# A change to a kernel

A Trainium2 kernel in raw Bass. Each change is traced through the code before it is run; then its result is given, and at the end why.

## The inputs

From the reference program:

~~~python
D_MODEL = 1024
BATCH = 1
SEQ = 512
DEPTH = 2
N_MIXERS = 2
EPS = 1e-6
POOL_WINDOWS = (2, 4, 8, 16)
N_POOL_GROUPS = len(POOL_WINDOWS)
POOL_GROUP_DIM = D_MODEL // N_POOL_GROUPS
HEAD_DIM = 64
N_HEADS = D_MODEL // HEAD_DIM
D_ATTN = N_HEADS * HEAD_DIM
ATTN_PATTERNS = ((128, 1), (512, 4), (2048, 16))
N_ATTN_GROUPS = len(ATTN_PATTERNS)
HEAD_GROUPS = tuple(N_HEADS // N_ATTN_GROUPS + (1 if g < N_HEADS % N_ATTN_GROUPS else 0) for g in range(N_ATTN_GROUPS))
ROPE_THETA = 10000.0
D_FF = -(-8 * D_MODEL // (3 * 256)) * 256
N_POOL_LAYERS = (DEPTH + 1) // 2
N_ATTN_LAYERS = DEPTH // 2
NEG_INF = -1e30
MIX_WIDTH = D_MODEL
SGU_CHUNK = 128
SGU_WIDTH = MIX_WIDTH // 2
SGU_GROUPS = 4
SGU_GROUP_DIM = SGU_WIDTH // SGU_GROUPS
ATT_WIDTH = MIX_WIDTH - SGU_WIDTH
ATT_HEAD_DIM = 64
ATT_HEADS = ATT_WIDTH // ATT_HEAD_DIM
IDX_HEADS = 4
IDX_HEAD_DIM = 64
TOPK_MAX = 256
ROPE_THETA_2 = 500000.0
ROPE_FRACTION = 4
D_FF_2 = 2816
Q_BLOCK = 128
RMS_EPS = 1e-6
def setup_inputs(seed=0):
    out = dict(first_inputs(seed))
    for name, value in second_inputs(seed + 1).items():
        if name != "x":
            out[name + "_2"] = value
    return out
def setup_inputs(seed=0):
    import zlib
    import numpy as np
    out = dict(_drawn_inputs(seed))
    spreads = {}
    factors = {'ada_b_2': 3.999,
     'norm_ffn1_2': 8.0,
     'norm_mix_2': 6.584,
     'sgu_b_2': 8.0,
     'norm_ffn2_2': 8.0,
     'final_norm_2': 2.73}
    for name, (base, spread) in spreads.items():
        noise = np.random.default_rng([zlib.crc32(name.encode()), seed]).standard_normal(out[name].shape)
        drawn = base * np.exp(spread * noise) if base else spread * noise
        out[name] = __import__('jax').numpy.asarray(drawn.astype(out[name].dtype))
    for name, factor in factors.items():
        out[name] = (out[name] * factor).astype(out[name].dtype)
    return out
~~~

## The kernel

This version passes the check below. Parts that the changes do not touch are left out, as marked.

~~~python
from contextlib import ExitStack
import numpy as np
import concourse.bass as bass
from concourse import mybir
P = 128
S = 512
D = 1024
KC = D // P
NB = S // P
DFF = 2816
NF = DFF // P
HD = 64
# ... lines 13 to 16 left out
RAW = 4
SPL = 2
POOL_LO = (10, 23)
BLOCKED = (2, 3, 4, 5)
F32 = mybir.dt.float32
FR = mybir.dt.float32r
# ... lines 23 to 25 left out
AX_X = mybir.AxisListType.X
POOL_WINDOWS = (2, 4, 8, 16)
HEAD_GROUPS = ((0, 6), (6, 11), (11, 16))
TOPK = 128
SGU_GROUPS = 4
IDX_HEADS = 4
# ... lines 32 to 38 left out
for _name, _n in (("norm_mix", 16), ("norm_ffn", 16), ("norm_final", 8), ("pool_scale", 8), ("c", 8),
                  ("f1", 16), ("mix2", 16), ("f2", 16), ("final2", 8)):
    VEC_ROWS[_name] = _at
    _at += _n
N_VEC = _at
# ... lines 44 to 64 stand in the diff
    masks = np.zeros((4, P, TRI[NB]), np.float32)
    bias = [np.where(rule, 0.0, NEG).astype(np.float32) for rule in rules]
    masks[0, :, 0:P], masks[0, :, P:3 * P] = bias[0][0:P, 0:P], bias[0][P:2 * P, 0:2 * P]
# ... lines 68 to 70 left out
    t = np.arange(16)
    ratio = np.stack([w / np.minimum(t + 1, w) for w in POOL_WINDOWS]).astype(np.float32)
    small = np.zeros((P, 83), np.float32)
    small[:, :64] = ratio.reshape(1, 64)
# ... lines 75 to 81 stand in the diff
    for lo, hi in HEAD_GROUPS:
        small[:, 67 + lo:67 + hi] = len(HEAD_GROUPS) / (hi - lo)
    return squares, rope, masks, small
def two_pi_parts():
    left, parts = 2.0 * np.pi, []
    for bits in (9, 9, 9):
        e = np.floor(np.log2(left))
        step = 2.0 ** (e - bits + 1)
# ... lines 90 to 94 left out
def program(nc, x, norm_mix, norm_ffn, norm_final, pool_w_in, pool_w_group, pool_scale, pool_w_out,
# ... lines 96 to 98 left out
    with ExitStack() as ctx:
# ... lines 100 to 102 left out
        def place(name, shape, dt=F32, at=None):
            size = int(np.prod(shape[1:])) * 4
            if at is None:
                at = cursor[0]
                cursor[0] += (size + 31) // 32 * 32
                assert cursor[0] <= arena_at + 212480, (name, cursor[0] - arena_at)
            return nc.alloc_sbuf_tensor_at(name, shape, dt, offset=at)
        xT = place("xT", [P, KC, S])
        h_hi = place("h_hi", [P, KC, S], FR)
        h_lo = place("h_lo", [P, KC, S], FR)
        raw = place("raw", [P, RAW, SLAB])
        w_hi = place("w_hi", [P, SPL, SLAB], FR)
        w_lo = place("w_lo", [P, SPL, SLAB], FR)
        ada_at = cursor[0]
        ada_w = place("ada_w", [P, 2, 4, 512])
        ada_acc = place("ada_acc", [P, 512])
# ... lines 119 to 125 stand in the diff
        work_at = cursor[0]
        work = place("work", [P, 4, S])
        vec = place("vec", [P, N_VEC])
# ... lines 129 to 135 stand in the diff
        scratch1 = place("scratch1", [P, 1])
        ada_cols = place("ada_cols", [P, S // 32])
        shift_sums = place("shift_sums", [P, 2, 2, 4])
# ... lines 139 to 146 stand in the diff
        act_hi = place("act_hi", [P, NF, S], FR, at=reg + NF * S * 4)
        act_f = place("act_f", [P, NF, S], at=reg)
        h_f = place("h_f", [P, KC, S], at=reg + 6 * S * 4)
# ... lines 150 to 167 left out
        uP = place("uP", [P, 8, 16 + S], at=ada_at)
        row_squares = place("row_squares", [P, NB, D], at=reg + 8 * S * 4 + NF * S * 4)
        p_hi = place("p_hi", [P, 8, S], FR, at=reg + 8 * S * 4)
        p_lo = place("p_lo", [P, 8, S], FR, at=reg + 8 * S * 4 + NF * S * 4)
# ... lines 172 to 180 stand in the diff
                "PTl": place("probsT_lo", [P, 3, S], FR, at=ada_at + 5 * S * 4)}
        def head_layout(prefix, n, more):
            got = layout(prefix, [("qTh", [P, n, S], FR), ("qTl", [P, n, S], FR), ("kTh", [P, n, S], FR),
                                  ("kTl", [P, n, S], FR)] + more)
            got["oT"] = place(prefix + "oT", [P, n, S], at=reg)
            got["fine"] = place(prefix + "fine", [P, 8, NB, 16], at=reg + 2 * n * S * 4)
            got["cTh"] = place(prefix + "cTh", [P, S], FR, at=reg + 3 * n * S * 4)
# ... lines 188 to 213 left out
        bank = [ctx.enter_context(nc.psum_tensor(f"bank{i}", [P, S], F32)) for i in range(8)]
        def sem(name):
            return ctx.enter_context(nc.semaphore(name))
# ... lines 217 to 219 left out
        s_xin = [sem(f"x_{half}_columns_loaded") for half in ("first", "last")]
# ... lines 221 to 224 left out
        s_used = sem("slab_used_by_pe")
# ... lines 226 to 235 left out
        s_actT = sem("tile_out_by_act")
# ... lines 237 to 250 left out
        s_ones = sem("ones_ready")
# ... lines 252 to 255 left out
        s_phaseld = sem("mix_tables_loaded")
        s_pos = sem("positions_loaded")
# ... lines 258 to 263 stand in the diff
        s_wi = sem("index_weights_ready")
        s_iwT = sem("index_weights_staged")
# ... lines 266 to 327 left out
        ROTATED = ("q", "k", "iq", "ik")
        A1_GROUPS = [(2, [(kind, 2 * j), (kind, 2 * j + 1)]) for kind in ("q", "k", "v") for j in range(4)]
        A2_GROUPS = [(2, [("iq", 0), ("iq", 1)]), (1, [("ik", 0)])]
        for kind in ("q", "k", "va", "u", "v"):
# ... lines 332 to 379 left out
        OUT_BANK = {"pool_out": 4, "out0": 0, "out1": 0, "out2": 0}
# ... lines 381 to 403 left out
        DILATED = HEAD_GROUPS[0][1]
# ... lines 405 to 420 left out
        AT0, DT0, a, d = {}, {}, 0, 0
# ... lines 422 to 430 left out
        FILL, at = {}, 2
# ... lines 432 to 444 left out
        def ring_bank(kind, n):
            return bank[2 + RING_AT[kind, n] % 2]
# ... lines 447 to 452 stand in the diff
            def load(r, src, i=0, shape=None, wait=True):
                if r >= RAW and wait:
# ... lines 455 to 460 left out
                dst = raw[:, r % RAW, :].rearrange("p (k c) -> p k c", c=shape)
                return sp.dma_start(dst, src).then_inc(s_load[r % RAW], 16)
# ... lines 463 to 511 left out
            for layer in range(2):
# ... lines 513 to 520 left out
                dst = raw[:, nk % RAW, :].rearrange("p (k c) -> p k c", c=P)
                ikw = kview(w)[:, :, OFF_IK:OFF_IK + HD]
                sp.dma_start(dst[:, :, 0:HD], ikw).then_inc(s_load[nk % RAW], 16)
                sp.dma_start(dst[:, :, HD:HD + IDX_HEADS], kview(w)[:, :, OFF_IW:OFF_IW + IDX_HEADS]).then_inc(s_ik2, 16)
                sp.dma_start(dst[:, :, HD + IDX_HEADS:P], ikw[:, :, IDX_HEADS:HD]).then_inc(s_ik2, 16)
# ... lines 526 to 540 left out
        def _(pool):
# ... lines 542 to 552 left out
            def mix_tables(m):
                pool.wait_ge(s_used, N0[f"proj{m}"])
                if m == 0:
                    pool.wait_ge(s_adastep, 8 * ADA_GATE_UP[1])
                    pool.dma_start(a1["cos"][:], rope_c.rearrange("p (n s) -> p n s", s=S)).then_inc(s_phaseld, 16)
# ... lines 558 to 565 left out
                pool.dma_start(a2["bbc"][:].rearrange("p g t -> p (g t)"),
                               sgu_b_2[l].rearrange("g t -> (g t)")[None, :].to_broadcast([P, 4 * P]))\
                    .then_inc(s_phaseld, 16)
            def positions(m):
                pool.wait_ge(s_used, N0[f"ffn{2 * m}"] + 74)
# ... lines 571 to 579 stand in the diff
                    nc.gpsimd.tensor_tensor(w_lo[:, n % SPL, :], raw_slab(n), w_hi[:, n % SPL, :].bitcast(F32),
                                            ALU.subtract).then_inc(s_lo, 1)
            for l in range(2):
                pool.dma_start(brows[0:N_MOD * KC, l, :],
                               ada_b_2[l].rearrange("(k p) -> k p", p=P)).then_inc(s_vecs2, 16)
            for name, v in (("norm_final", norm_final), ("final2", final_norm_2)):
                r = VEC_ROWS[name]
                pool.dma_start(vrows[r:r + KC, :], v.rearrange("(k p) -> k p", p=P)).then_inc(s_vecs2, 16)
# ... lines 588 to 593 stand in the diff
            pool.wait_ge(s_used, N0["ffn2"] + 74)
# ... lines 595 to 607 stand in the diff
        @block.scalar
        def _(act):
            steps = [0]
            def link(ins):
                steps[0] += 1
                ins.then_inc(s_act, 1)
                act.wait_ge(s_act, steps[0])
            def split_hi(nb, i=0):
# ... lines 616 to 622 left out
                if nb >= SPL:
                    act.wait_ge(s_used, nb - SPL + 1 + 4 * i)
                nc.scalar.activation(w_hi[:, nb % SPL, :], raw_slab(nb), ACT.Copy).then_inc(s_hi, 1)
# ... lines 626 to 648 left out
            def deviation(q):
# ... lines 650 to 652 left out
                nc.scalar.activation(sd4[:, 0, :], bank[7][:, 0:NB], ACT.Sqrt, bias=small[:, 65:66]).then_inc(s_sd, 1)
# ... lines 654 to 656 left out
            def first_deviation():
                nc.scalar.activation(sd4[:, 0, :], sd4[:, 3, :], ACT.Sqrt, bias=small[:, 65:66]).then_inc(s_sd, 1)
# ... lines 659 to 700 left out
            def blocked_ffn(f):
# ... lines 702 to 719 left out
                def sum_hi(x):
# ... lines 721 to 724 left out
                    for k in range(4):
                        add = shift_sums[:, l, which, k:k + 1] if x == 0 else mod[:, shift + 4 + k:shift + 5 + k]
# ... lines 727 to 838 left out
            def project(m, groups, bufs):
                nb, at = N0[f"proj{m}"], AT0[f"proj{m}"]
                n, tile, staged = nb, 0, 0
                rotated = 0
# ... lines 843 to 849 left out
                turning = []
                for g, (slabs, tiles) in enumerate(groups + [(0, [])]):
# ... lines 852 to 855 left out
                    for j in range(slabs):
# ... lines 857 to 865 left out
                        if m and slot - 1 in SGU_AT:
                            for head in SGU_AT[slot - 1]:
                                act.wait_ge(s_sgu, 4 * (m - 1) + head + 1)
                                nc.scalar.activation(bufs["sgu_hi"][:, head, :], work[:, head, :], ACT.Copy).then_inc(s_hhi, 1)
                        if m and slot == 20:
                            nc.scalar.activation(scratch1[:], small[:, 65:66], ACT.Exp)
                        if m == 0 and g == 0 and j == 0:
                            deviation(2)
                    n += slabs
# ... lines 875 to 881 stand in the diff
                    for kind, idx in turning:
                        if kind == "v" and m == 0:
                            if idx < V_EARLY:
                                act.wait_ge(s_vn, idx + 1)
# ... lines 886 to 902 stand in the diff
                        if kind == "ik":
                            nc.scalar.activation(bufs["ikTh"][HD:P, 0, :], bufs["rot"][0:HD, rotated % 2, :], ACT.Copy)
                            nc.scalar.activation(bufs["ikTh"][0:HD, 0, :], bufs["rot"][0:HD, rotated % 2, :], ACT.Copy)\
                                .then_inc(s_roth, 1)
                        elif m == 0 and 2 * idx >= DILATED:
                            nc.scalar.activation(classes(bufs[kind + "Th"][:, idx, :]), by_class(bufs["rot"][:, rotated % 2, :]),
                                                 ACT.Copy).then_inc(s_roth, 1)
# ... lines 910 to 913 left out
                    turning = [t for t in tiles if t[0] in ROTATED or t[0] == "v" or (m and t[0] == "va")]
                    for kind, idx in tiles:
                        if m == 0 and kind == "v":
                            continue
                        act.wait_ge(s_used, n)
                        src = bank[2 * (g % 2) + idx % 2][:]
                        if kind == "u":
                            nc.scalar.activation(bufs["uT"][:, idx, :], src, ACT.Gelu).then_inc(s_actT, 1)
                            continue
                        if staged >= 2:
                            act.wait_ge(s_post, PO0[m] + staged - 1)
                        if kind in ROTATED:
# ... lines 926 to 932 stand in the diff
                        staged += 1
            def mix(m):
# ... lines 935 to 937 left out
                def probs_hi(u):
# ... lines 939 to 942 left out
                    nc.scalar.activation(b_["PTh"][:, u % 3, 0:n], ring_bank("probs", u)[:, 0:n], ACT.Copy).then_inc(s_pth, 1)
# ... lines 944 to 950 left out
                def scaled_hi(b):
                    act.wait_ge(s_on, ON0[m] + 2 * b + 2)
                    nc.scalar.activation(h_hi[:, 4:8, b * P:(b + 1) * P], work[:, b % 2, :].rearrange("p (n q) -> p n q", q=P),
                                         ACT.Copy).then_inc(s_hhi, 1)
# ... lines 955 to 982 left out
                repeat_coefs(NB - 1)
                o_out(nh - 1)
# ... lines 985 to 991 stand in the diff
                def probs_hi(s):
                    h, at, _ = A0[s]
# ... lines 994 to 997 left out
                    nc.scalar.activation(b_["PTh"][:, h % 2, at * P:at * P + n], bank[2 + s % 2][:, 0:n], ACT.Copy).then_inc(s_pth, 1)
                def o_out(h):
                    act.wait_ge(s_pv, h + 1)
                    dst = b_["oT"][HD * (h % 2):HD * (h % 2) + HD, h // 2, :]
                    src = bank[4 + h % 2][0:HD, :]
                    if h >= DILATED:
                        dst, src = dst.rearrange("p (j r) -> p j r", r=4), src.rearrange("p (r j) -> p j r", r=4)
                    nc.scalar.activation(dst, src, ACT.Copy).then_inc(s_o, 1)
# ... lines 1006 to 1031 left out
                nc.scalar.activation(b_["sumsT"][0:20, :], bank[7][0:20, :], ACT.Copy).then_inc(s_sumA, 1)
# ... lines 1033 to 1036 left out
                for n in range(nh // 2 + 2):
                    if n < nh // 2:
                        repeat_coefs(n)
                    if n >= 2:
                        c = n - 2
                        act.wait_ge(s_on, c + 2)
                        nc.scalar.activation(a1["out_hi"][:, c, :], work[:, c % 2, :], ACT.Copy).then_inc(s_hhi, 1)
            act.dma_start(squares[:], squares_c.rearrange("p (n c) -> p n c", c=P)).then_inc(s_const, 16)
            act.dma_start(small[:], small_c).then_inc(s_const, 16)
# ... lines 1046 to 1124 left out
        def _(dve):
            steps = [0]
            V = nc.vector
            def link(ins):
                steps[0] += 1
                ins.then_inc(s_dve, 1)
                dve.wait_ge(s_dve, steps[0])
# ... lines 1132 to 1150 left out
            def rstd_columns(q):
                inv = sd4[:, 1, :]
                if q == 5:
                    first = sd4[:, 3, :]
# ... lines 1155 to 1198 left out
            def blocked_ffn(f):
# ... lines 1200 to 1228 left out
                def sum_lo(x):
# ... lines 1230 to 1233 left out
                    for k in range(4):
                        dve.wait_ge(s_shi, 10 * o + 4 * x + k + 1)
                        add = shift_sums[:, l, which, k:k + 1] if x == 0 else mod[:, shift + 4 + k:shift + 5 + k]
                        V.scalar_tensor_tensor(out=s_tile[:, x, 1, k, :], in0=sum_f[:, x, k, :], scalar=add,
                                               in1=s_tile[:, x, 0, k, :].bitcast(F32), op0=ALU.add, op1=ALU.subtract).then_inc(s_slo, 1)
                def body(p, i, last=False):
# ... lines 1240 to 1242 left out
                    def add(at, src, j, copied):
# ... lines 1244 to 1307 left out
            def ffn(f, q_next, gate):
# ... lines 1309 to 1327 left out
                def ada_out(done, src, i=0):
                    dve.wait_ge(s_adamm, done + 1 + i)
                    for r in range(4):
                        rows = slice(32 * r, 32 * r + 32)
# ... lines 1332 to 1458 left out
            def out_phase(name, q_next, gate):
                nb, dt = N0[name], DT0[name]
                for j in range(4):
# ... lines 1462 to 1464 left out
                    for c in (2 * j, 2 * j + 1):
                        dve.wait_ge(s_used, nb + 2 * j + 2)
# ... lines 1467 to 1473 left out
            def rope_tables(m, step):
                pi = float(np.float32(3.1415925))
                r, ang, t, pos = (side["ang"][:, j, :] for j in range(4))
# ... lines 1477 to 1488 left out
                src = ang
                for part in two_pi_parts():
                    link(V.scalar_tensor_tensor(out=r, in0=t, scalar=-part, in1=src, op0=ALU.mult, op1=ALU.add))
                    src = r
                if quarter:
# ... lines 1494 to 1499 stand in the diff
                pending = []
                dve.wait_ge(s_phaseld, PHASE_LD[m])
                def scaled_values(tiles, masks=0):
# ... lines 1503 to 1514 stand in the diff
                    for n, (_, idx) in enumerate(tiles):
                        if idx < V_EARLY:
                            dve.wait_ge(s_vh, idx + 1)
                            ins = V.tensor_tensor(value_lo(idx), bufs["vN"][:, idx % 2, :], bufs["vh"][:, idx, :].bitcast(F32),
                                                  ALU.subtract).then_inc(s_post, 1)
                        else:
                            dve.wait_ge(s_vn, idx + 1)
                            dve.sem_inc(s_post, 1)
                def posts(tiles):
                    if m == 0 and tiles and tiles[0][0] == "v":
# ... lines 1525 to 1534 stand in the diff
                                            bufs["vNh"][:, :, v].bitcast(F32), ALU.subtract).then_inc(s_post, 1)
                            continue
                        if kind == "va":
                            continue
# ... lines 1539 to 1549 stand in the diff
                            V.tensor_tensor(bufs["ikTl"][0:HD, 0, :], rot[0:HD, :], bufs["ikTh"][0:HD, 0, :].bitcast(F32),
                                            ALU.subtract).then_inc(s_post, 1)
                        elif m == 0 and 2 * idx >= DILATED:
                            V.tensor_tensor(classes(bufs[kind + "Tl"][:, idx, :]), by_class(rot),
                                            classes(bufs[kind + "Th"][:, idx, :].bitcast(F32)), ALU.subtract).then_inc(s_post, 1)
                        else:
                            V.tensor_tensor(bufs[kind + "Tl"][:, idx, :], rot, bufs[kind + "Th"][:, idx, :].bitcast(F32),
                                            ALU.subtract).then_inc(s_post, 1)
                def take_rotated(g, tiles, first):
# ... lines 1559 to 1576 stand in the diff
                        w = bufs["score"][:, TRI[b]:TRI[b + 1]]
                        dve.wait_ge(s_relu, y + 1)
                        if x == 0:
# ... lines 1580 to 1583 left out
                        V.scalar_tensor_tensor(out=w, in0=work[:, x % 2, 0:(b + 1) * P], scalar=bufs["wi"][:, b, h:h + 1],
                                               in1=bufs["causal"][:, TRI[b]:TRI[b + 1]] if h == 0 else w,
                                               op0=ALU.mult, op1=ALU.add).then_inc(s_idx, 1)
                for g, (slabs, tiles) in enumerate(groups):
                    for j in range(slabs):
# ... lines 1589 to 1598 left out
                                ins = V.tensor_tensor(bufs["cos"][:, table, :], bufs["cos"][:, table, :], bank[6][:], ALU.mult)
# ... lines 1600 to 1615 left out
                        if m and slot == 22:
                            dve.wait_ge(s_lo, nb + POOL_LO[1])
# ... lines 1618 to 1626 left out
                    if m and g == 6:
                        dve.wait_ge(s_wtr, m)
                        V.tensor_tensor(bufs["wT"][:], bank[7][:].rearrange("p (g t) -> p g t", t=P),
                                        upper.unsqueeze(1).to_broadcast([P, 4, P]), ALU.mult).then_inc(s_wT, 1)
# ... lines 1631 to 1651 left out
            def sgu(m, bufs, g):
                dve.wait_ge(s_sgumm, 4 * (m - 1) + g + 1)
                dve.wait_ge(s_actT, AT0[f"proj{m}"] + TILE_U + g + 1)
                dst = work[:, g, :]
# ... lines 1656 to 1766 left out
            def dilated_attention():
# ... lines 1768 to 1777 left out
                def o_out(h):
                    dve.wait_ge(s_pv, h + 1)
                    V.tensor_copy(bufs["oT"][0:HD, h // 2, :].rearrange("p (j r) -> p j r", r=4),
                                  bank[4][0:HD, :].rearrange("p (r j) -> p j r", r=4)).then_inc(s_ov, 1)
# ... lines 1782 to 1807 left out
                V.tensor_tensor(F[:, 0], least.to_broadcast([P, NB, 16]), nmx, ALU.subtract).then_inc(s_aw, 1)
# ... lines 1809 to 1824 left out
                for n in range(nh // 2 + 1):
# ... lines 1826 to 1834 left out
                    if n:
                        c = n - 1
                        dve.wait_ge(s_hhi, base + c + 1)
                        V.tensor_tensor(a1["out_lo"][:, c, :], work[:, (n - 1) % 2, :], a1["out_hi"][:, c, :].bitcast(F32),
# ... lines 1839 to 1852 stand in the diff
                V.tensor_copy(xT[:, k, :], bank[X_BANKS[k % 4]][:]).then_inc(s_x, 1)
                if k == 2:
# ... lines 1855 to 1872 left out
            def window(j, n):
                g, c, t = 3 - j, 6 - 2 * j + n, 2 * j + n
                dve.wait_ge(s_actT, t + 1)
                if t:
                    dve.wait_ge(s_win, t)
                for step in range(g + 1):
                    sh, dst = 2 ** step, winA[:, step % 2, :]
# ... lines 1880 to 1885 left out
                V.scalar_tensor_tensor(out=pP[:, n, :], in0=src, scalar=1.0 / POOL_WINDOWS[g], in1=uP[:, c, 16:16 + S],
                                       op0=ALU.mult, op1=ALU.subtract).then_inc(s_win, 1)
            def pool_lo(j, n):
                c = 6 - 2 * j + n
                dve.wait_ge(s_phi, 2 * j + n + 1)
                V.tensor_tensor(p_lo[:, c, :], pP[:, n, :], p_hi[:, c, :].bitcast(F32), ALU.subtract).then_inc(s_plo, 1)
            for j in range(4):
                dve.wait_ge(s_used, nb + 2 * j + 2)
                for n, c in enumerate((6 - 2 * j, 7 - 2 * j)):
                    V.tensor_tensor(uP[:, c, 16:16 + S], bank[2 * (j % 2) + n][:], rstd_all[:], ALU.mult).then_inc(s_actT, 1)
# ... lines 1896 to 1905 left out
            for j in range(2):
                split_lo(nb + j + 2)
                for n, c in enumerate(range(4 - 4 * j, 8 - 4 * j)):
                    dve.wait_ge(s_ahi, 4 * j + n + 1)
                    r = VEC_ROWS["pool_scale"] + c
                    V.scalar_tensor_tensor(out=act_lo[:, c ^ 4, :], in0=bank[c][:], scalar=vec[:, r:r + 1],
                                           in1=act_hi[:, c ^ 4, :].bitcast(F32), op0=ALU.mult, op1=ALU.subtract).then_inc(s_alo, 1)
# ... lines 1913 to 1936 left out
            V.tensor_tensor(token_sums[:, 2 * NB:3 * NB], token_sums[:, 0:NB], token_sums[:, NB:2 * NB], ALU.add).then_inc(s_ratio, 1)
# ... lines 1938 to 1944 left out
        def _(pe):
            T = nc.tensor
# ... lines 1947 to 1956 left out
            def first_pair(nb, banks, mh, ml, hi_ready, lo_ready, between=None):
                def both(k, parts):
                    hi, lo = slab(nb + k // 4, 256)
                    for c in range(2):
                        at = slice(c * P, (c + 1) * P)
                        dst, wh, wl = bank[banks[c]][:], hi[:, k % 4, at], lo[:, k % 4, at]
# ... lines 1963 to 1965 left out
                        else:
                            ins = T.matmul(dst, wh, ml[:, k, :], start=False, stop=k == KC - 1)
                            if k % 4 == 3 and c == 1:
                                ins.then_inc(s_used, 1)
# ... lines 1970 to 1980 left out
            def half_pair(nb, half, banks, mh, ml, ready=None, i=0, midway=None):
# ... lines 1982 to 1992 left out
                    ins = mm3(bank[banks[c]][:], hi[:, j, c * P:(c + 1) * P], lo[:, j, c * P:(c + 1) * P],
                              mh[:, k, :], ml[:, k, :], k == 0, k == KC - 1)
# ... lines 1995 to 2001 stand in the diff
                if q == 2:
                    sums.append((q, sumsq[:], sq[:, 0, :], NB, [slice(r, S, 4) for r in range(4)]))
                if q == 4:
                    sums.append((5, work[:, 0, :], work[:, 1, :], NB, blocks))
                for n, total, _, at, tokens in sums:
# ... lines 2007 to 2034 left out
            def blocked_ffn(f, hname):
# ... lines 2036 to 2043 left out
                def product(p, j, i):
                    m, e, b = n + 4 + 7 * p + j, 30 * o + 3 * p, p + 1
                    one = bank[(1 + p) % 2]
                    dst = (one, bank[2], one, bank[3], one, bank[2], one)[j]
# ... lines 2048 to 2084 left out
            def ffn(f, hname):
# ... lines 2086 to 2124 left out
                def down(half, kk, i=0, loop=False, signal=False, step=2):
# ... lines 2126 to 2130 left out
                    for c in range(4):
                        if f < 2 and half == 0 and kk == 0 and c == 3:
                            pe.wait_ge(s_mod, ADA_DOWN[f][0])
                        for j in range(2):
# ... lines 2135 to 2139 left out
                            dst = bank[(4 if half == 0 else 0) + c][:].rearrange("p (o s) -> p o s", o=1)
# ... lines 2141 to 2144 left out
                    ins.then_inc(s_used, 1)
# ... lines 2146 to 2178 left out
            def out_phase(name, mh, ml, ready, free, between=None):
# ... lines 2180 to 2182 left out
                for j in range(4):
                    if j >= 2:
                        pe.wait_ge(s_x, free_x[name] + 2 * (j - 1))
                    first = OUT_BANK[name] + 2 * (j % 2)
                    if j == 0 and between is not None:
                        first_pair(nb, (first, first + 1), mh, ml, H0["attn0"], H0["attn0"], between)
                    else:
                        pair(nb + 2 * j, (first, first + 1), mh, ml, ready if j == 0 else None)
            free_x = {"pool_out": 8, "out0": 24, "out1": 56, "out2": 80}
# ... lines 2192 to 2222 stand in the diff
                    if x0 == 0:
                        pe.wait_ge(s_post, PO0[m] + 3)
# ... lines 2225 to 2227 left out
                    q, k = slice(b * P, (b + 1) * P), slice(0, (b + 1) * P)
# ... lines 2229 to 2234 left out
                for g, (slabs, tiles) in enumerate(groups):
                    if g >= 2:
                        pe.wait_ge(s_actT, at + counts[g - 2])
                        pe.wait_ge(s_dveT2, RO0[m] + turned[g - 2])
# ... lines 2239 to 2253 left out
                    else:
# ... lines 2255 to 2259 left out
                        ins.then_inc(s_used, 1)
# ... lines 2261 to 2271 left out
                    if m and g == 2:
                        pe.wait_ge(s_iwT, m)
                        rows = slice(HD, HD + IDX_HEADS)
# ... lines 2275 to 2417 left out
            def dilated_attention():
                nh, bufs, n_steps = 16, a1, len(A0)
                pe.wait_ge(s_actT, AT0["out0"])
                def values(h):
# ... lines 2422 to 2432 left out
                    for k in (0, 2, 1, 3):
                        v = slice(k * P + HD * (h % 2), k * P + HD * (h % 2) + HD)
                        if h < DILATED:
                            dst, pt, fresh = slice(k * P, min(k + 2, NB) * P), slice(2 * k * P, min(2 * k + 2, 7) * P), k == 0
                        else:
                            dst, pt, fresh = slice(k * P, (k + 1) * P), slice(k * P, (k + 1) * P), True
# ... lines 2439 to 2575 left out
~~~

## The check

Each version is built for the chip and then run in the instruction-level simulator with its race detector on. The run must end, and the outputs must be finite and agree with the reference within bounds. A version can fail by a data race, a semaphore race, a deadlock, NaN or inf, wrong values, a read of memory that it has not written, or a refusal by the build. The simulator fills memory that was never written with NaN and refuses most reads of bytes that still belong to an earlier tile. The race detector takes semaphore waits and drains, with what follows from them, as order. Queue order serves between TensorE's matmuls and transposes, except in the row-tile case below; on another engine it does not order a compute instruction's write after an earlier compute instruction's read, whatever the distance. It also counts as data races, when nothing orders them, two engines on one PSUM bank and 32-partition quadrant, reads included; two matmuls from different row tiles of one tiling mode into one bank and quadrant; and two Pool instructions in which different Q7 cores both read or both write the same 16 partitions, the cores being counted from each operand's start partition. A wait on an engine's compute instruction covers its earlier compute instructions. Most reads of SBUF or PSUM bytes last written under another tensor's name are refused, padding included.

## Change 1, to the kernel above

~~~diff
--- before.py
+++ after.py
@@ -44,21 +44,14 @@
 TRI = [64 * b * (b + 1) for b in range(NB + 1)]
 def constants():
     ident = np.eye(P, dtype=np.float32)
-    half_turn = np.zeros((P, P), np.float32)
-    part_turn = np.zeros((P, P), np.float32)
-    for h in (0, HD):
-        for d in range(HD // 2):
-            half_turn[h + d + HD // 2, h + d] = -1.0
-            half_turn[h + d, h + d + HD // 2] = 1.0
-        for d in range(HD // 8):
-            part_turn[h + d + HD // 8, h + d] = -1.0
-            part_turn[h + d, h + d + HD // 8] = 1.0
+    quarters = np.tile(np.eye(32, dtype=np.float32), (4, 4))
     upper = np.triu(np.ones((P, P), np.float32))
-    squares = np.concatenate([ident, half_turn, part_turn, upper], 1)
+    squares = np.concatenate([ident, quarters, upper], 1)
     f1 = (1.0 / (np.float32(10000.0) ** (np.arange(0, HD, 2, dtype=np.float32) / np.float32(HD)))).astype(np.float32)
     ang = (np.arange(S, dtype=np.float32)[None, :] * f1[:, None]).astype(np.float32)
     ang = np.tile(ang, (4, 1)).astype(np.float64)
-    rope = np.concatenate([np.cos(ang), np.sin(ang)], 1).astype(np.float32)
+    sign = np.where(np.arange(P) % HD < HD // 2, -1.0, 1.0)[:, None]
+    rope = np.concatenate([np.cos(ang), sign * np.sin(ang)], 1).astype(np.float32)
     q = np.arange(S)[:, None]
     k = np.arange(S)[None, :]
     rules = [(q >= k) & (q - k <= 128), (q >= k) & ((q - k) % 4 == 0), (q >= k) & ((q - k) % 16 == 0), q >= k]
@@ -75,7 +68,7 @@
     rot = HD // 4
     f2 = np.float32(500000.0) ** (-np.arange(0, rot, 2, dtype=np.float32) / np.float32(rot))
     for h in (0, HD):
-        small[h:h + rot // 2, 64] = f2
+        small[h:h + rot // 2, 64] = -f2
         small[h + rot // 2:h + rot, 64] = f2
     small[:, 65] = EPS
     small[:, 66] = 1.0
@@ -119,7 +112,7 @@
         sumsq = place("sumsq", [P, S])
         sq_at = cursor[0]
         sq = place("sq", [P, 2, S])
-        turn_hi = place("turn_hi", [P, 2, P], FR)
+        warm = place("warm", [P, 2 * P], FR)
         ones_r = place("ones_r", [P, P], FR)
         sd4 = place("sd4", [P, 4, NB])
         sd_turned = place("sd_turned", [P, 2, NB])
@@ -129,7 +122,7 @@
         adab = place("adab", [P, 2 * N_MOD * KC])
         mod = place("mod", [P, 2 * N_MOD * KC])
         coefs = place("coefs", [P, 2, 5, KC])
-        squares = place("squares", [P, 4, P])
+        squares = place("squares", [P, 3, P])
         small = place("small", [P, 83])
         ones = place("ones", [P, 1])
         cact = place("cact", [P, KC])
@@ -139,8 +132,7 @@
         reg = arena_at + (cursor[0] - arena_at + 1023) // 1024 * 1024
         REG_END = reg + 2 * NF * S * 4
         assert REG_END <= arena_at + 212480, REG_END - arena_at
-        ident, upper = squares[:, 0, :], squares[:, 3, :]
-        quarter_sum = squares[:, 1, :]
+        ident, quarter_sum, upper = (squares[:, n, :] for n in range(3))
         ada_turned = place("ada_turned", [P, S // 32, 32], at=sq_at)
         rstd_all = sumsq
         act_lo = place("act_lo", [P, NF, S], FR, at=reg)
@@ -172,9 +164,9 @@
         winA = place("winA", [P, 2, 16 + S], at=reg + 17 * S * 4)
         pP = place("pP", [P, 2, S], at=reg + 19 * S * 4 + 256)
         BF = mybir.dt.bfloat16
-        side = {"st_hi": place("st_hi", [P, 2, S], FR, at=ada_at), "st_lo": place("st_lo", [P, 2, S], FR, at=ada_at + 2 * S * 4),
+        side = {"st": place("st", [P, 2, S], at=ada_at), "swap": place("swap", [P, 2, S], at=ada_at + 2 * S * 4),
                 "st_v": place("st_v", [P, 2, S], at=ada_at), "ang": place("ang", [P, 4, S], at=ada_at),
-                "rot": place("rot", [P, 2, S], at=ada_at + 4 * S * 4), "turned": place("turned", [P, S], at=ada_at + 6 * S * 4),
+                "rot": place("rot", [P, 2, S], at=ada_at + 4 * S * 4),
                 "cos": place("cos", [P, 2, S], at=ada_at + 7 * S * 4),
                 "P": place("probs", [P, 2, S], at=ada_at),
                 "PTh": place("probsT_hi", [P, 3, S], FR, at=ada_at + 2 * S * 4),
@@ -258,6 +250,7 @@
         s_dveT2 = sem("staged_tile_out_by_dve")
         s_rot = sem("rotated_tile_ready")
         s_roth = sem("rotated_hi_ready")
+        s_swap = [sem(f"tile_with_halves_swapped_in_slot{j}") for j in range(2)]
         s_postmm = sem("post_mm_done")
         s_post = sem("post_done")
         s_iw = sem("index_weights_mm")
@@ -447,6 +440,9 @@
         INDEX_SLOTS = (7, 9, 11)
         PO0 = [0, 24, 24 + 19]
         RO0 = [0, 16, 16 + 11]
+        TO0 = [0, 8, 16]
+        def swap_count(m, i):
+            return 64 * (((0, 8, 14), (0, 8, 13))[i % 2][m] + i // 2 + 1)
         block = ctx.enter_context(nc.Block())
         @block.sync
         def _(sp):
@@ -571,9 +567,17 @@
                 if m == 1:
                     pool.wait_ge(s_adastep, 8 * ADA_DOWN[3][0])
                 pool.dma_start(side["ang"][:, 3, :].bitcast(I32), positions_2[0:1, :].to_broadcast([P, S])).then_inc(s_pos, 16)
-            def project_lo(m):
+            def swap_halves(m, i):
+                rows = HD // 2 if m == 0 else HD // 8
+                pool.wait_ge(s_actT, AT0[f"proj{m}"] + i + 1)
+                if i >= 2:
+                    pool.wait_ge(s_rot, RO0[m] + i - 1)
+                for h in (0, HD):
+                    for to, src in ((h, h + rows), (h + rows, h)):
+                        pool.dma_start(side["swap"][to:to + rows, i % 2, :], side["st"][src:src + rows, i % 2, :]).then_inc(s_swap[i % 2], 16)
+            def project_lo(m, slabs):
                 nb = N0[f"proj{m}"]
-                for n in range(nb + POOL_LO[0], nb + POOL_LO[1]):
+                for n in range(nb + slabs[0], nb + slabs[1]):
                     pool.wait_ge(s_hi, n + 1)
                     if n == nb + POOL_LO[0]:
                         pool.wait_ge(s_lo, n)
@@ -588,6 +592,8 @@
             pool.wait_ge(s_win, 8)
             ada_loads(0, ADA_GATE_UP[1])
             mix_tables(0)
+            for i in range(16):
+                swap_halves(0, i)
             pool.wait_ge(s_pv, ATT[1]["p0"])
             ada_loads(ADA_GATE_UP[1], ADA_UNITS)
             ada_loads(ADA_UNITS, ADA_DOWN[2][0])
@@ -595,13 +601,23 @@
             ada_loads(ADA_DOWN[2][0], ADA_DOWN[3][0])
             positions(1)
             mix_tables(1)
-            project_lo(1)
+            for i in range(9):
+                swap_halves(1, i)
+            project_lo(1, (POOL_LO[0], POOL_LO[0] + 3))
+            for i in (9, 10):
+                swap_halves(1, i)
+            project_lo(1, (POOL_LO[0] + 3, POOL_LO[1]))
             pool.wait_ge(s_pv, ATT[2]["p0"])
             pool.wait_ge(s_used, N0["ffn3"] + 74)
             ada_loads(ADA_DOWN[3][0], 2 * ADA_UNITS)
             positions(2)
             mix_tables(2)
-            project_lo(2)
+            for i in range(9):
+                swap_halves(2, i)
+            project_lo(2, (POOL_LO[0], POOL_LO[0] + 3))
+            for i in (9, 10):
+                swap_halves(2, i)
+            project_lo(2, (POOL_LO[0] + 3, POOL_LO[1]))
             pool.wait_ge(s_alo, ACT0[5] + NF)
             pool.dma_start(final_gain, final_norm_2[None, :].to_broadcast([P, D])).then_inc(s_gain, 16)
         PHASE_LD = [64, 64 + 64, 64 + 128]
@@ -875,7 +891,10 @@
                     if m == 0 and tiles and tiles[0][0] == "v":
                         for _, idx in tiles:
                             act.wait_ge(s_used, n)
-                            act.wait_ge(s_postmm, staged - 1)
+                            if idx < 2:
+                                act.wait_ge(s_swap[staged % 2], swap_count(0, staged - 2))
+                            else:
+                                act.wait_ge(s_postmm, idx - 1)
                             nc.scalar.activation(bufs["st_v"][:, staged % 2, :], bank[2 * (g % 2) + idx % 2][:], ACT.Copy)\
                                 .then_inc(s_actT, 1)
                             staged += 1
@@ -886,17 +905,17 @@
                                 nc.scalar.activation(bufs["vh"][:, idx, :], bufs["vN"][:, idx % 2, :], ACT.Copy).then_inc(s_vh, 1)
                             continue
                         if kind == "v":
-                            aux = bank[4 + (staged - len(turning) + turning.index((kind, idx))) % 2]
-                            act.wait_ge(s_postmm, PO0[m] + staged - len(turning) + turning.index((kind, idx)) + 1)
+                            aux = bank[4 + idx % 2]
+                            act.wait_ge(s_postmm, TO0[m] + 4 + idx + 1)
                             nc.scalar.activation(bufs["vNh"][:, :, idx * P:(idx + 1) * P], aux[:].rearrange("p (b d) -> p b d", d=P),
                                                  ACT.Copy).then_inc(s_vh, 1)
                             continue
                         if kind == "va":
                             j = PO0[m] + staged - len(turning) + turning.index((kind, idx))
-                            act.wait_ge(s_postmm, j + 1)
+                            act.wait_ge(s_postmm, TO0[m] + idx + 1)
                             act.wait_ge(s_post, j)
                             nc.scalar.activation(bufs["vaN"][:, :, idx * P:(idx + 1) * P],
-                                                 bank[4 + (j - PO0[m]) % 2][:].rearrange("p (b d) -> p b d", d=P), ACT.Copy)\
+                                                 bank[4 + idx % 2][:].rearrange("p (b d) -> p b d", d=P), ACT.Copy)\
                                 .then_inc(s_post, 1)
                             continue
                         act.wait_ge(s_rot, RO0[m] + rotated + 1)
@@ -926,7 +945,7 @@
                             if kind == "ik":
                                 rows = slice(HD, HD + IDX_HEADS)
                                 nc.scalar.activation(bufs["score"][rows, 0:S], src[rows, :], ACT.Copy).then_inc(s_iwT, 1)
-                            nc.scalar.activation(bufs["st_hi"][:, staged % 2, :], src, ACT.Copy).then_inc(s_actT, 1)
+                            nc.scalar.activation(bufs["st"][:, staged % 2, :], src, ACT.Copy).then_inc(s_actT, 1)
                         else:
                             nc.scalar.activation(bufs["st_v"][:, staged % 2, :], src,
                                                  ACT.Gelu if kind == "va" else ACT.Copy).then_inc(s_actT, 1)
@@ -985,7 +1004,7 @@
                 scaled_hi(NB - 1)
             def dilated_attention():
                 nh, b_, n_steps = 16, a1, len(A0)
-                act.wait_ge(s_postmm, 24)
+                act.wait_ge(s_postmm, 8)
                 def split_v(c):
                     act.wait_ge(s_vn, c + 1)
                     nc.scalar.activation(h_hi[:, c, :], b_["vN"][:, c % 2, :], ACT.Copy).then_inc(s_vh, 1)
@@ -1494,6 +1513,8 @@
                     link(V.tensor_scalar(r, r, float(np.pi / 2), None, ALU.add))
                 V.tensor_scalar(side["cos"][:, j, :], r, pi, -pi, ALU.min, ALU.max).then_inc(s_tab, 1)
                 dve.wait_ge(s_tab, 2 * (m - 1) + j + 1)
+                if step == 4:
+                    link(V.memset(side["swap"][:], 0.0))
             def project(m, groups, bufs):
                 nb = N0[f"proj{m}"]
                 n, post = nb, [0]
@@ -1503,12 +1524,12 @@
                     first = post[0]
                     post[0] += len(tiles)
                     for n, (_, idx) in enumerate(tiles):
-                        dve.wait_ge(s_postmm, first + n + 1)
+                        dve.wait_ge(s_postmm, idx + 1)
                         if idx >= 2:
                             dve.wait_ge(s_post, first + n - 1)
                         rstd = sd_turned if 2 * idx >= DILATED else sd4
                         ins = V.tensor_tensor(bufs["vN"][:, idx % 2, :].rearrange("p (b d) -> p b d", d=P),
-                                              bank[4 + (first + n) % 2][:].rearrange("p (b d) -> p b d", d=P),
+                                              bank[4 + idx % 2][:].rearrange("p (b d) -> p b d", d=P),
                                               rstd[:, 1, :].unsqueeze(2).to_broadcast([P, NB, P]), ALU.mult).then_inc(s_vn, 1)
                     for s in range(masks):
                         mask_step(s)
@@ -1525,10 +1546,9 @@
                         scaled_values(tiles, 2 if tiles[-1][1] == V_EARLY - 1 else 0)
                         return
                     for kind, idx in tiles:
-                        j = post[0]
                         post[0] += 1
-                        aux = bank[4 + j % 2]
                         if m and kind == "v":
+                            aux = bank[4 + idx % 2]
                             dve.wait_ge(s_vh, V0[m] + idx + 1)
                             v = slice(idx * P, (idx + 1) * P)
                             V.tensor_tensor(bufs["vNl"][:, :, v], aux[:].rearrange("p (b d) -> p b d", d=P),
@@ -1539,11 +1559,10 @@
                         i = rotated[0]
                         rotated[0] += 1
                         rot = bufs["rot"][:, i % 2, :]
-                        dve.wait_ge(s_postmm, PO0[m] + j + 1)
-                        if i:
-                            dve.wait_ge(s_rot, RO0[m] + i)
-                        link(V.tensor_tensor(bufs["turned"][:], aux[:], bufs["cos"][:, 1, :], ALU.mult))
-                        V.tensor_tensor(rot, rot, bufs["turned"][:], ALU.add).then_inc(s_rot, 1)
+                        swap = bufs["swap"][:, i % 2, :]
+                        dve.wait_ge(s_swap[i % 2], swap_count(m, i))
+                        link(V.tensor_tensor(swap, swap, bufs["cos"][:, 1, :], ALU.mult))
+                        V.tensor_tensor(rot, rot, swap, ALU.add).then_inc(s_rot, 1)
                         dve.wait_ge(s_roth, RO0[m] + i + 1)
                         if kind == "ik":
                             V.tensor_tensor(bufs["ikTl"][HD:P, 0, :], rot[0:HD, :], bufs["ikTh"][0:HD, 0, :].bitcast(F32), ALU.subtract)
@@ -1559,18 +1578,16 @@
                     for c, (kind, idx) in enumerate(tiles):
                         if kind not in ROTATED:
                             continue
-                        j, i = staged[0], taken[0]
-                        staged[0] += 1
+                        i = taken[0]
                         taken[0] += 1
                         src = bank[2 * (g % 2) + idx % 2][:]
                         dve.wait_ge(s_actT, AT0[f"proj{m}"] + first + c + 1)
-                        V.tensor_tensor(bufs["st_lo"][:, j % 2, :], src, bufs["st_hi"][:, j % 2, :].bitcast(F32), ALU.subtract)
                         if m:
                             dve.wait_ge(s_sin, 2 * m)
                         if i >= 2:
                             dve.wait_ge(s_post, PO0[m] + i - 1)
                         V.tensor_tensor(bufs["rot"][:, i % 2, :], src, bufs["cos"][:, 0, :], ALU.mult).then_inc(s_dveT2, 1)
-                staged, taken, rotated, first = [0], [0], [0], 0
+                taken, rotated, first = [0], [0], 0
                 def index_sums(x0):
                     for x in (x0, x0 + 1):
                         y, b, h = 12 * (m - 1) + x, x // 4 + 1, x % 4
@@ -1839,14 +1856,10 @@
                                         ALU.subtract).then_inc(s_hlo, 1)
             V.memset(ones[:], 1.0 / D).then_inc(s_ones, 1)
             V.memset(ones_r[:].bitcast(F32), 1.0).then_inc(s_ones, 1)
+            V.memset(warm[:].bitcast(F32), 1.0).then_inc(s_ones, 1)
             link(V.memset(winA[:, :, 0:16], 0.0))
             link(V.memset(uP[:, :, 0:16], 0.0))
             dve.wait_ge(s_const, 32)
-            V.tensor_copy(turn_hi[:], squares[:, 1:3, :]).then_inc(s_ones, 1)
-            dve.wait_ge(s_ones, 3)
-            link(V.tensor_reduce(quarter_sum[:, 0:32], ident.rearrange("p (g c) -> p c g", c=32), AX_X, ALU.add))
-            link(V.tensor_copy(quarter_sum[:, 32:P].rearrange("p (n c) -> p n c", c=32),
-                               quarter_sum[:, 0:32].unsqueeze(1).to_broadcast([P, 3, 32])))
             nb = N0["pool_in"]
             for k in range(KC):
                 dve.wait_ge(s_xtr, k + 1)
@@ -1995,7 +2008,7 @@
                 ins.then_inc(s_used, 1)
             def keep_warm(n, dst=4):
                 for _ in range(n):
-                    T.matmul(bank[dst][:, 0:2 * P], ones_r[:], turn_hi[:].rearrange("p n c -> p (n c)"), start=True, stop=True)
+                    T.matmul(bank[dst][:, 0:2 * P], ones_r[:], warm[:], start=True, stop=True)
             def square_sums(q):
                 blocks = [slice(b * P, (b + 1) * P) for b in range(NB)]
                 sums = [(q, sumsq[:], sq[:, 0, :], 0, blocks)]
@@ -2192,31 +2205,24 @@
             def project(m, groups, bufs, hname):
                 nb, at = N0[f"proj{m}"], AT0[f"proj{m}"]
                 n, post, tiles_done = nb, [0], 0
-                turn = turn_hi[:, min(m, 1), :]
-                rotated = [0]
                 pending = []
                 counts, turned = [], []
                 def posts(tiles):
                     for kind, idx, tile in tiles:
-                        if kind == "u":
+                        if kind not in ("v", "va"):
                             continue
                         j = post[0]
                         post[0] += 1
-                        aux = bank[4 + j % 2]
+                        aux = bank[4 + idx % 2]
                         pe.wait_ge(s_actT, at + tile + 1)
-                        if m == 0 and kind == "v" and idx >= 2:
+                        if m == 0 and idx >= 2:
                             pe.wait_ge(s_vn, idx - 1)
-                        elif j >= 2:
-                            pe.wait_ge(s_post, PO0[m] + j - 1)
-                        if kind in ("v", "va"):
-                            for b in range(NB):
-                                tokens = slice(b, S, 4) if m == 0 and 2 * idx >= DILATED else slice(b * P, (b + 1) * P)
-                                ins = T.transpose(aux[:, b * P:(b + 1) * P], bufs["st_v"][:, j % 2, tokens], ident)
-                        else:
-                            T.matmul(aux[:], turn, bufs["st_hi"][:, j % 2, :], start=True, stop=False)
-                            pe.wait_ge(s_dveT2, RO0[m] + rotated[0] + 1)
-                            ins = T.matmul(aux[:], turn, bufs["st_lo"][:, j % 2, :], start=False, stop=True)
-                            rotated[0] += 1
+                        elif m and j >= 2:
+                            pe.wait_ge(s_post, PO0[m] + 11 + j - 1)
+                        staged = (16 if m == 0 else 11) + j
+                        for b in range(NB):
+                            tokens = slice(b, S, 4) if m == 0 and 2 * idx >= DILATED else slice(b * P, (b + 1) * P)
+                            ins = T.transpose(aux[:, b * P:(b + 1) * P], bufs["st_v"][:, staged % 2, tokens], ident)
                         ins.then_inc(s_postmm, 1)
                 def index_scores(x0):
                     y, b, j = 12 * (m - 1) + x0, x0 // 4 + 1, x0 % 4 // 2
~~~

### Trace

1. Hunks in order.
- constants: `half_turn`/`part_turn` go, `quarters` arrives, `squares` is 3 blocks wide, the sine table is signed.
- `small[h.., 64] = -f2` for the first 8 rows of each half.
- `turn_hi` becomes `warm`; `squares` is [P,3,P]; `quarter_sum` is loaded.
- `side`: `st` (ada_at), `swap` (+4096 B), no `turned`.
- `s_swap[2]`, `TO0`, `swap_count`.
- Pool: `swap_halves`, split `project_lo`.
- ACT: v/va waits and banks by `idx`, `st` staging, `s_postmm, 8`.
- DVE: memset of `swap`; v banks; posts use `swap`; `st_lo` write gone; start-up memset of `warm`.
- PE: `keep_warm`; rotation matmuls removed from `posts`.

2. Constants. The old product with `half_turn` gave row h+d the value -st[h+d+32], and row h+d+32 the value +st[h+d]. The DMA pair `((h, h + rows), (h + rows, h))` gives the same exchange unsigned, and `sign` is -1 for `% HD < HD // 2`. They agree. For m>0, row h+d (d<8) carries -f2: its sine is negated and cosine is even. Rows 16..63 of each head have frequency 0, so sine 0.
`quarters[p,c]` is 1 when p%32 equals c%32, which is what the removed reduce and copy built. `squares` is 384 wide and the load uses c=P, giving 3 blocks.

3. Does the range reduction survive negative angles? `r = t*(-part)+src` is symmetric if t is a rounded quotient. The lines that form t are left out, so nothing printed contradicts it.

4. `swap_count`. Four DMAs of 16 make 64 per tile. m=0 has 16 tiles, 8 per slot; m=1 has 2+1+4+4=11, six in slot 0 and five in slot 1. Bases (0,8,14) and (0,8,13) match. Last of m=0: i=15 gives 64*8=512. First of m=2 in slot 0: 64*15.
Can a later tile's increments meet an earlier wait? Tile i waits `s_rot >= RO0+i-1`, that is, rotation i-2 done, and DVE signals that only after its wait on `s_swap[i % 2]` for i-2. Two tiles of one slot are never in flight together. The Trainium skill's DMA page warns about two DMAs in flight sharing a semaphore; here each slot has its own, and the full sum is awaited.

5. `st` reuse. ACT stages tile 2 after `s_post >= PO0+1`; post 0 follows DVE's wait on swap 0, so that DMA has finished reading slot 0. DVE no longer reads `st`. For v in m=0, staged=16 waits `swap_count(0, 14)`=512 on slot 0; staged=17 waits 512 on slot 1. idx 2 waits `s_postmm` 1, transpose 0 done. For m=1, va at staged 11 waits `s_post` PO0+10, covering tile 9 of slot 1. Closed.

6. `swap` writes in m=0. Rows 0..127 are all covered by the four 32-row DMAs. Earlier occupants are `uP` and `ada_w`: Pool waited `s_win, 8` and then, in `mix_tables(0)`, `s_adastep` 8*ADA_GATE_UP[1], before any swap DMA. The first write is ordered.

7. Rotation on DVE. After the swap wait, `link(V.tensor_tensor(swap, swap, cos...))` waits for its own completion, then `rot + swap`. Who now orders the read of `rot` after the multiply in `take_rotated`? The removed route ran through PE on `s_dveT2`. The link's wait is on a later DVE instruction and covers earlier ones, so it holds. The dropped `s_rot` wait protected the single `turned`; `swap` is double and DVE waits `s_roth` anyway before the next post. Rewriting `rot` is guarded by `s_post >= PO0+i-1`.

8. Rows 16..63 in m>0. The DMAs write only 8 rows at a time, so 96 rows come from `memset(side["swap"][:], 0.0)`, under the right name. Multiplication in place leaves 0 times finite sine, still 0. The memset overlaps `ang` slots 2 and 3 (t and pos); the wait on `s_tab` just above it covers their DVE readers. If step 4 is the last step, nothing of `ang` returns.
Is the memset ordered before Pool's first swap DMA of m=1? Pool waits `s_actT` for tile 0. ACT cannot stage it before `s_used`, which needs PE's slabs, whose low parts 0..9 DVE makes. `take_rotated` needs `s_sin, 2 * m`, so all table steps precede it on DVE, and ACT must not overwrite `r` before then. If the steps precede the low splits or h_lo, the chain holds. The call sites are left out; no printed line breaks it.

9. Deadlock in m=0. Swap 15 needs rotation 13 (group 6). ACT's group 8 waits for swap 15 before turning group 7, but group 6 was turned in group 7. It proceeds.

10. Deadlock in m=1. Groups take slabs 0-1, 2, 3-4, 5-6, 7-8, 9-10. Tile 8 needs slabs up to 8, whose lows are DVE's (POOL_LO starts at 10). Swap 8 needs rotation 6, of group 3, turned in group 4. Pool then makes lows 10, 11, 12. Slab 12's high part needs slab 10 used, available without swaps 9 and 10. Swaps 9 and 10 need tiles 9 and 10 staged and rotations 7 and 8, turned by ACT in group 5. ACT's group 6 may split 13 and 14, needing slabs 11 and 12 used, whose lows exist. Then it turns group 5 with swaps 9 and 10 done. The 3-slab cut fits. The second call begins at nb+13, and its skipped `s_lo` wait is needed only at the engine handover.

11. Transposes. `s_postmm` totals 8 per m: TO0 0, 8, 16 agree with 8 v, then 4 va + 4 v. `TO0[m] + 4 + idx + 1` is v after va. PE reads slot (11+j)%2, matching ACT's staged. Bank 4+idx%2 is the same on PE, ACT and DVE. Reuse: j=2 waits `s_post` PO0+12, which is va 0 evacuated; j=4 (v 0, bank 4) waits PO0+14, va 2. In m=0 idx 2 waits `s_vn` 1. Entry into banks 4 and 5 at j=0 follows `s_actT`, itself behind `s_post` PO0+10 or the swaps. `s_postmm, 24` to 8 is consistent; any other wait on it in left-out lines cannot be checked.

12. `warm` is memset through the same bitcast as `ones_r`, as the third `s_ones` increment, replacing the old third. [P,256] into half of bank 4 is legal. DMA operands are fp32 to fp32 with partitions in dim 0; `squares` shrinks, so space falls.

13. Nothing printed fails. The riskiest access is the Pool DMA into `swap` against DVE's reads, closed by `pool.wait_ge(s_rot, RO0[m] + i - 1)`. What remains uncertain is the unseen place of rope step 4 and the rounding of negative angles. The forecast is a pass.

Verdict before the run: it passes the check (chance of passing: 71 in 100).

### Result

The version passed the check. It also gave the right result on a Trainium2 chip.

## Why change 1 passed

A near version failed with a data race:

~~~text
PsumBankConflict: PSUM bank conflict (core 0): DVE READ(bank0) and the earlier Activation READ(bank0) both use PSUM bank 0, partitions 0-31, and nothing orders them: the earlier instruction is Activation instruction #210 and engine DVE is only synchronized with Activation instructions through #209.
Prior Instruction I-1798 : ACT Activation wait:S[slab_used_by_pe]>=86 out=[dt.float32@st_96_set:[[1024, 128], [1, 512]]] in=[dt.float32@bank0_set:[[512, 128], [1, 512]], 0, 1, 0] func=ActivationFunctionType.Copy  update:S[tile_out_by_act]++1
[cut]
~~~

From that version to this one:

~~~diff
--- before.py
+++ after.py
@@ -251,5 +251,5 @@
         s_rot = sem("rotated_tile_ready")
         s_roth = sem("rotated_hi_ready")
-        s_swap = sem("tile_with_halves_swapped")
+        s_swap = [sem(f"tile_with_halves_swapped_in_slot{j}") for j in range(2)]
         s_postmm = sem("post_mm_done")
         s_post = sem("post_done")
@@ -442,4 +442,6 @@
         RO0 = [0, 16, 16 + 11]
         TO0 = [0, 8, 16]
+        def swap_count(m, i):
+            return 64 * (((0, 8, 14), (0, 8, 13))[i % 2][m] + i // 2 + 1)
         block = ctx.enter_context(nc.Block())
         @block.sync
@@ -573,5 +575,5 @@
                 for h in (0, HD):
                     for to, src in ((h, h + rows), (h + rows, h)):
-                        pool.dma_start(side["swap"][to:to + rows, i % 2, :], side["st"][src:src + rows, i % 2, :]).then_inc(s_swap, 16)
+                        pool.dma_start(side["swap"][to:to + rows, i % 2, :], side["st"][src:src + rows, i % 2, :]).then_inc(s_swap[i % 2], 16)
             def project_lo(m, slabs):
                 nb = N0[f"proj{m}"]
@@ -891,5 +893,5 @@
                             act.wait_ge(s_used, n)
                             if idx < 2:
-                                act.wait_ge(s_swap, 64 * (staged - 1))
+                                act.wait_ge(s_swap[staged % 2], swap_count(0, staged - 2))
                             else:
                                 act.wait_ge(s_postmm, idx - 1)
@@ -1559,5 +1561,5 @@
                         rot = bufs["rot"][:, i % 2, :]
                         swap = bufs["swap"][:, i % 2, :]
-                        dve.wait_ge(s_swap, 64 * (RO0[m] + i + 1))
+                        dve.wait_ge(s_swap[i % 2], swap_count(m, i))
                         link(V.tensor_tensor(swap, swap, bufs["cos"][:, 1, :], ALU.mult))
                         V.tensor_tensor(rot, rot, swap, ALU.add).then_inc(s_rot, 1)
@@ -1580,5 +1582,5 @@
                         taken[0] += 1
                         src = bank[2 * (g % 2) + idx % 2][:]
-                        dve.wait_ge(s_used, n)
+                        dve.wait_ge(s_actT, AT0[f"proj{m}"] + first + c + 1)
                         if m:
                             dve.wait_ge(s_sin, 2 * m)
~~~

The easiest place to break is `take_rotated`. The change deletes the subtraction into `st_lo`, so DVE no longer reads ACT's staged tile there. Its remaining access is the multiply from `bank[2 * (g % 2) + idx % 2]`, which needs PE's result and the cosine table as data, not ACT's staged tile.

ACT still copies the same bank into `st`. The kept line `dve.wait_ge(s_actT, AT0[f"proj{m}"] + first + c + 1)` makes DVE wait for that copy.

The near version had `dve.wait_ge(s_used, n)` instead. Both engines could then start once PE was done. The message names this ACT copy: it waits on `slab_used_by_pe`, writes `st_96_set`, increments `tile_out_by_act`, and is instruction #210, while DVE was synchronized only through #209. The DVE read it names in bank 0 is likely this multiply; its line is cut.

The rule comes from the check and the message: two engines on one PSUM bank and partition quadrant need order, reads included. The Trainium skill's PSUM page reports the same for ScalarE and VectorE reads on the chip.

The near diff also splits `s_swap` by slot. No printed message shows a failure there; the shared form's separate effect is not run. With two semaphores, the `s_rot` wait keeps two tiles of one slot from being in flight together.

The trace in hindsight. The forecast was right. Steps 4, 5, 7 and 11 carried it: separate slot counts, staged-tile reuse, rotation order and renumbered transposes. The trace has a gap: step 5 notes that DVE no longer reads `st`, and step 7 uses `take_rotated`, yet neither asks what keeps ACT's and DVE's reads of the same bank apart, which is where the near version failed. Step 13 chose the `swap` DMA as riskiest instead. Steps 3, 8 and 10 rested partly on left-out lines (the rounded quotient, the call sites of the table steps, the slab lookahead); step 11 left other `s_postmm` waits open. The pass settles these doubts for the tested inputs and schedule, and the chip run gave the right result.

To carry over. When a change removes a data dependency between ACT and DVE, check whether the wait that served it also kept their reads of one PSUM bank apart; a shared wait on PE's result does not order the two readers.
